# A change to a kernel

A Trainium2 kernel in Tile. Each change is traced through the code before it is run; then its result is given, and at the end why.

## The inputs

From the reference program:

~~~python
D_MODEL = 1024
BATCH = 1
SEQ = 512
DEPTH = 2
SSM_GROUP_CH = 16
SSM_GROUPS = D_MODEL // 32
SSM_WIDTH = SSM_GROUPS * SSM_GROUP_CH
SSM_STATE = 64
DT_MIN = 1e-3
DT_MAX = 1e-1
EIG_CLIP = 1e-4
HEAD_DIM = 64
ATTN_HEADS = D_MODEL // 128
ATTN_WIDTH = ATTN_HEADS * HEAD_DIM
Q_BLOCK = 128
N_IN = SSM_WIDTH + 3 * ATTN_WIDTH + ATTN_HEADS + 2 * D_MODEL
D_FF = ((8 * D_MODEL + 3 * 256 - 1) // (3 * 256)) * 256
N_MOD = 6
RMS_EPS = 1e-6
kernel_name = "hybrid_s5_fox_gated_block"
_drawn_inputs = setup_inputs
def setup_inputs(seed: int = 0) -> dict:
    key = jax.random.key(seed)
    ks = jax.random.split(key, 32)
    f32 = jnp.float32
    nrm = lambda k, shape, s: jax.random.normal(k, shape, f32) * s
    L, D, G, P, H = DEPTH, D_MODEL, SSM_GROUPS, SSM_STATE, SSM_GROUP_CH
    lam_im0 = jnp.pi * jnp.arange(P, dtype=f32)
    return {
        "x": nrm(ks[0], (BATCH, SEQ, D), 1.0),
        "c": nrm(ks[1], (BATCH, D), 1.0),
        "w_ada": nrm(ks[2], (L, D, N_MOD * D), 0.5 * D ** -0.5),
        "b_ada": nrm(ks[3], (L, N_MOD * D), 0.02),
        "g_pre_mix": 1.0 + nrm(ks[4], (L, D), 0.02),
        "g_post_mix": 1.0 + nrm(ks[5], (L, D), 0.02),
        "g_pre_ffn": 1.0 + nrm(ks[6], (L, D), 0.02),
        "g_post_ffn": 1.0 + nrm(ks[7], (L, D), 0.02),
        "w_in": nrm(ks[8], (L, D, N_IN), D ** -0.5),
        "lam_re": -0.5 + nrm(ks[9], (L, G, P), 0.01),
        "lam_im": lam_im0 + nrm(ks[10], (L, G, P), 0.01),
        "log_dt": jax.random.uniform(ks[11], (L, G), f32, math.log(DT_MIN), math.log(DT_MAX)),
        "b_re": nrm(ks[12], (L, G, P, H), (2 * H) ** -0.5),
        "b_im": nrm(ks[13], (L, G, P, H), (2 * H) ** -0.5),
        "c_re": nrm(ks[14], (L, G, H, P), (2 * P) ** -0.5),
        "c_im": nrm(ks[15], (L, G, H, P), (2 * P) ** -0.5),
        "d_skip": nrm(ks[16], (L, SSM_WIDTH), 1.0),
        "w_glu": nrm(ks[17], (L, SSM_WIDTH, SSM_WIDTH), SSM_WIDTH ** -0.5),
        "b_glu": nrm(ks[18], (L, SSM_WIDTH), 0.02),
        "b_f": jax.random.uniform(ks[19], (L, ATTN_HEADS), f32, 1.0, 5.0),
        "w_pa": nrm(ks[20], (L, SSM_WIDTH, D), SSM_WIDTH ** -0.5),
        "w_pb": nrm(ks[21], (L, ATTN_WIDTH, D), ATTN_WIDTH ** -0.5),
        "w_o": nrm(ks[22], (L, D, D), D ** -0.5),
        "w_ffn_gate": nrm(ks[23], (L, D, D_FF), D ** -0.5),
        "w_ffn_up": nrm(ks[24], (L, D, D_FF), D ** -0.5),
        "w_ffn_down": nrm(ks[25], (L, D_FF, D), D_FF ** -0.5),
    }
def setup_inputs(seed=0):
    import zlib
    import numpy as np
    out = dict(_drawn_inputs(seed))
    spreads = {}
    factors = {'g_pre_mix': 5.599,
     'g_post_mix': 6.293,
     'g_pre_ffn': 5.119,
     'g_post_ffn': 6.879,
     'lam_re': 64.0,
     'lam_im': 11.197,
     'log_dt': 15.536,
     'b_re': 20.527,
     'b_im': 20.955,
     'c_re': 20.299,
     'c_im': 18.779,
     'b_glu': 8.0}
    for name, (base, spread) in spreads.items():
        noise = np.random.default_rng([zlib.crc32(name.encode()), seed]).standard_normal(out[name].shape)
        drawn = base * np.exp(spread * noise) if base else spread * noise
        out[name] = __import__('jax').numpy.asarray(drawn.astype(out[name].dtype))
    for name, factor in factors.items():
        out[name] = (out[name] * factor).astype(out[name].dtype)
    return out
~~~

## The kernel

This version passes the check below. Parts that the changes do not touch are left out, as marked.

~~~python
import contextlib
import numpy as np
import concourse.bacc as bacc
import concourse.bass as bass
import concourse.tile as tile
from concourse import mybir
from concourse.bass_utils import run_bass_kernel_spmd
from concourse.masks import make_causal_mask, make_identity
F32 = mybir.dt.float32
F32R = mybir.dt.float32r
BF16 = mybir.dt.bfloat16
I32 = mybir.dt.int32
# ... lines 13 to 15 left out
L, S, D, FF = 2, 512, 1024, 2816
KT = D // 128
FT = FF // 128
H = 8
# ... lines 20 to 35 stand in the diff
        for e in list(self.side):
            if e[0] <= self.t:
                self.step(e)
    def wait(self, cond):
        while not cond():
            e = min(self.side, key=lambda e: e[0])
            self.t = max(self.t, e[0])
            self.step(e)
    def run(self, jobs, look=11.0, ring=3):
        i, ahead, held, got = 0, 0.0, 0, []
        for k, (cost, (_, n), prep, body) in enumerate(jobs):
            while i < len(jobs) and (i <= k or (ahead < look and held + jobs[i][1][0] <= ring)):
                c, (m, _), p, _ = jobs[i]
                got.append(p() if p else None)
                ahead += c
                held += m
                i += 1
            body(got.pop(0))
            ahead -= cost
            held -= n
            self.poll()
# ... lines 57 to 63 stand in the diff
        if kw.get("tile_position", (0, 0))[1]:
            W.t += 0.025
        else:
            W.t += n / 2400 * (1 if rhs.dtype != F32 else 2 if kw.get("is_transpose") else 4)
    with contextlib.ExitStack() as ctx:
        ctx.enter_context(tc.manual_schedule(engines={mybir.EngineType.PE}))
        cp = ctx.enter_context(tc.tile_pool(name="cp", bufs=1))
        wp = ctx.enter_context(tc.tile_pool(name="wp", bufs=2))
        bp = ctx.enter_context(tc.tile_pool(name="bp", bufs=1))
        qp = ctx.enter_context(tc.tile_pool(name="qp", bufs=11))
        tp = ctx.enter_context(tc.tile_pool(name="tp", bufs=4))
        sp = ctx.enter_context(tc.tile_pool(name="sp", bufs=4))
        pg = ctx.enter_context(tc.tile_pool(name="pg", bufs=4, space=PSUM))
        ps = ctx.enter_context(tc.tile_pool(name="ps", bufs=2, space=PSUM))
        def slot(i, dt=F32, name="b", shape=(128, 4, 512)):
            return bp.tile(list(shape), dt, tag=f"slot{i}", name=name)
        def quad(shape=(128, 2, 512), dt=F32, name="p"):
            return qp.tile(list(shape), dt, tag="quad", name=name)
        def tmp(shape=(128, 512), dt=F32, name="t"):
            return tp.tile(list(shape), dt, tag="tmp", name=name)
# ... lines 84 to 87 left out
        def gps(name="gp"):
            return pg.tile([128, 512], F32, tag="g", name=name)
# ... lines 90 to 92 left out
            return ps.tile([128, 512], F32, tag="s", name=name)
        xT = cp.tile([128, KT, S], F32, name="xT")
        vec = cp.tile([128, L, NV], F32, name="vec")
        lam = cp.tile([128, 3, L * NP], F32, name="lam")
# ... lines 97 to 104 stand in the diff
        identb = cp.tile([128, 128], BF16, name="identb")
        make_identity(nc, identb)
        maskb = cp.tile([128, 128], BF16, name="maskb")
# ... lines 108 to 115 stand in the diff
        modg = cp.tile([128, L, 4, 8], F32, name="modg")
        hbg = cp.tile([128, L, 4], F32, name="hbg")
        v.tensor_scalar(hbg, vec[:, :, VBG:VBG + 4], 0.5, None, ALU.mult)
        have = set()
        def derive(l, m, c0, c1):
            sl = mod[:, l, 8 * m + c0:8 * m + c1]
            def gv(at):
                return vec[:, l, at + c0:at + c1]
            if m == 1:
                v.scalar_tensor_tensor(modg[:, l, 0, c0:c1], sl, 1.0, gv(VG1), ALU.add, ALU.mult)
            elif m == 4:
                v.scalar_tensor_tensor(modg[:, l, 2, c0:c1], sl, 1.0, gv(VG3), ALU.add, ALU.mult)
# ... lines 128 to 133 left out
        def ada_first(q):
            p = mps("adap")
            for kh in range(2):
                w = slot(4 + (2 * q + kh) % 6, name="aw0", shape=(128, 4, 4, 128))
                nc.sync.dma_start(w, a["w_ada0"][q, kh])
                wv = w.rearrange("p k m (j i) -> p k j m i", j=4)
                for k in range(4):
                    kt = 4 * kh + k
                    for j in range(4):
                        mm(p[32 * j:32 * j + 32, 0:128], cond[:, kt:kt + 1].to_broadcast([128, 32]),
                           wv[:, k, j], start=(kt == 0), stop=(kt == KT - 1), tile_position=(0, 32 * j))
            tr = tmp([128, 2, 2, 32], name="adat")
            v.transpose(tr.rearrange("p a b c -> p (a b c)"), p[:, 0:128])
            for m in range(2):
                c0, c1 = 2 * q, 2 * q + 2
                v.tensor_tensor(mod[:, 0, 8 * m + c0:8 * m + c1], tr[:, m, :, 0],
                                vec[:, 0, 8 * m + c0:8 * m + c1], ALU.add)
                derive(0, m, c0, c1)
        def ada_later(ns, pace):
            for n in ns:
                l, m = divmod(n, 6)
                for hf in range(2):
                    acc = sp.tile([128, 512], F32, tag="acc", name="acc", bufs=1)
                    for q in range(4):
                        w = wp.tile([128, 1024], F32, tag="wraw", name="aw", bufs=3)
                        nc.sync.dma_start(w, a["w_ada"][n - 2, hf, q])
                        for i in range(2):
# ... lines 161 to 164 left out
                            else:
                                v.scalar_tensor_tensor(acc, wk, cond[:, kt:kt + 1], acc, ALU.mult, ALU.add)
                        yield pace if q < 3 else pace + 2.0
                    p = aps("adap")
                    av = acc.rearrange("p (m j i) -> p m j i", m=4, j=4)
                    for j in range(4):
                        mm(p[32 * j:32 * j + 32, 0:128], ones, av[:, :, j, :], start=True, stop=True,
                           tile_position=(0, 32 * j))
                    tr = tmp([128, 128], name="adat")
                    v.transpose(tr, p[:, 0:128])
                    c0, c1 = 4 * hf, 4 * hf + 4
                    v.tensor_tensor(mod[:, l, 8 * m + c0:8 * m + c1],
# ... lines 177 to 191 stand in the diff
        def at_slot(i):
            t = slot(i, F32R, "kept", (128, 2, 1024))
            return t[:, 0], t[:, 1]
        ALL = slice(0, 512)
        HALF = (slice(0, 256), slice(256, 512))
        def gemm(p, w, xs, kts, off=0, first=True, last=True, cs=ALL):
            hi, lo = w
            n = len(kts)
            for i, kt in enumerate(kts):
                c = off + 128 * i
                xh, xl = (x[:, cs] for x in xs(kt))
                mm(p[:, cs], hi[:, c:c + 128], xh, start=(first and i == 0), stop=False)
# ... lines 204 to 212 left out
        def rms_sums(sqs, n):
            nt = n // 128
            p = mps("ssp")
            for t in range(nt):
                for i, sq in enumerate(sqs):
                    mm(p[:, t:t + 1], sq[:, 128 * t:128 * t + 128], ones[:, 0:1],
                       start=(i == 0), stop=(i == len(sqs) - 1))
                    W.t += 0.2
            m, y, t1, t2 = (sp.tile([128, nt], F32, tag=x, name=x, bufs=2) for x in ("nm", "ny", "nt", "nu"))
            yi = sp.tile([128, nt], I32, tag="nyi", name="nyi", bufs=2)
            v.tensor_scalar(m, p[:, 0:nt], 1.0 / D, 1e-6, ALU.mult, ALU.add)
            v.tensor_scalar(yi, m.bitcast(I32), 1, None, ALU.arith_shift_right)
            v.tensor_scalar(yi, yi, -1, 0x5f3759df, ALU.mult, ALU.add)
            g0 = yi.bitcast(F32)
            v.tensor_tensor(t1, g0, g0, ALU.mult)
            v.tensor_tensor(t1, t1, m, ALU.mult)
            v.scalar_tensor_tensor(t2, t1, -10.0 / 3, t1, ALU.add, ALU.mult)
            v.scalar_tensor_tensor(y, t2, 5.0, g0, ALU.add, ALU.mult)
            v.scalar_tensor_tensor(t1, y, 0.375 * 0.375, y, ALU.mult, ALU.mult)
            v.tensor_tensor(t1, t1, m, ALU.mult)
            v.scalar_tensor_tensor(y, t1, -3.0, y, ALU.add, ALU.mult)
            f = -0.5 * 0.375
            return y, f
        def rms_bcast(yf, n):
            y, f = yf
            q = mps("rbp")
            for t in range(n // 128):
                mm(q[:, 128 * t:128 * t + 128], y[:, t:t + 1].to_broadcast([128, 128]), ident,
                   start=True, stop=True)
            rb = half("rb") if n == 256 else tmp(name="rb")
            sc.mul(rb, q[:, 0:n], f)
# ... lines 244 to 255 stand in the diff
        def h_pair(l, which, hs, rb, j, cs):
            gi, si = (0, 0) if which == 0 else (2, 24)
            n = cs.stop - cs.start
            if n > 256:
                w = [tmp([128, n], name="hw") for _ in range(2)]
                for i in range(2):
                    v.tensor_tensor(w[i], xT[:, 2 * j + i, cs], rb, ALU.mult)
            else:
                t = ch("hw")
                w = [t[:, 0], t[:, 1]]
                v.tensor_tensor(t, xT[:, 2 * j:2 * j + 2, cs], rb.unsqueeze(1).to_broadcast([128, 2, n]), ALU.mult)
            hi, lo = (x[j // 2][:, 2 * (j % 2):2 * (j % 2) + 2, cs] for x in hs)
            for i in range(2):
                k = 2 * j + i
                v.tensor_scalar(w[i], w[i], modg[:, l, gi, k:k + 1], mod[:, l, si + k:si + k + 1],
                                ALU.mult, ALU.add)
# ... lines 272 to 278 stand in the diff
        class Next:
            def __init__(self, r):
                self.r, self.hs, self.made = r, None, [0, 0]
            def ready(self, hf, j=4):
                W.wait(lambda: self.made[hf] >= j)
# ... lines 284 to 290 stand in the diff
            if not last:
                sq = ch("sq")
            for j in range(4):
                t = ys[j // 2][:, 2 * (j % 2):2 * (j % 2) + 2, cs]
                xs = xT[:, 2 * j:2 * j + 2, cs]
# ... lines 296 to 299 left out
                elif j == 0:
                    sc.activation(sq, xs, AF.Square)
                else:
                    t = ch("sqt")
                    sc.activation(t, xs, AF.Square)
# ... lines 305 to 312 stand in the diff
                nxt.hs = new_h(nxt.r)
            nl, nw = (l, 1) if which == 0 else (l + 1, 0)
            need = {(nl, 3 * nw), (nl, 3 * nw + 1)}
            while not need <= have:
                yield 1.0
            for j in range(4):
                h_pair(nl, nw, nxt.hs, rb, j, cs)
                nxt.made[hf] = j + 1
                yield 1.9
        def y_tile(l, which, ys, acc, p, m, k, cs):
            gi = 1 if which == 0 else 3
# ... lines 324 to 334 stand in the diff
        def sm():
            t, n = bank
            bank[1] = n + 1
            return t[n % 64 // 32][:, n % 32]
# ... lines 339 to 342 left out
        def TS(x, s1, op0, s2=None, op1=None):
            o = sm()
            if op1 is None:
# ... lines 346 to 371 left out
        def cmul(xr, xi, yr, yi):
            re = TT(TT(xr, yr, ALU.mult), TT(xi, yi, ALU.mult), ALU.subtract)
            im = TT(TT(xr, yi, ALU.mult), TT(xi, yr, ALU.mult), ALU.add)
# ... lines 375 to 386 left out
        def ssm_small():
# ... lines 388 to 406 left out
            sq = held[:, 4]
# ... lines 408 to 419 left out
            c0 = TS(p, 1.0, ALU.add)
# ... lines 421 to 427 left out
            for k, (x, y) in ((1, (0, 0)), (2, (1, 0)), (3, (1, 1))):
                re, im = cmul(lp[x][0], lp[x][1], lp[y][0], lp[y][1])
# ... lines 430 to 441 left out
            re, im = cmul(br, lp[0][1], gr, gi)
# ... lines 443 to 456 left out
        def rotate(e, tab, ph, n, npr):
            sh = [128, 2, npr, n]
            pb = [x.unsqueeze(1).unsqueeze(3).to_broadcast(sh) for x in ph]
            xy = quad([128, 2, 2, npr, n], name="rt")
            x, y = xy[:, 0], xy[:, 1]
            src = tab[:, :, :, 0:n]
            e.tensor_tensor(x, src, pb[0], ALU.mult)
            e.tensor_tensor(y, src, pb[1], ALU.mult)
            e.tensor_tensor(tab[:, 0, :, n:2 * n], x[:, 0], y[:, 1], ALU.subtract)
            e.tensor_tensor(tab[:, 1, :, n:2 * n], x[:, 1], y[:, 0], ALU.add)
        def ssm_quarter(l, q, st):
            ps4 = slice(NP * l + 4 * q, NP * l + 4 * q + 4)
            C = quad([128, 1024], name="C")
            bc = C[:, 0:256].rearrange("p (k a b) -> p k a b", k=4, a=4)
# ... lines 471 to 477 stand in the diff
            def pmul(e, w, pw, pn, n, re, im, k0):
                sh = [128, 4, n, 16]
                wb = [w[:, i].unsqueeze(2).to_broadcast(sh) for i in range(2)]
                pb = [x[:, ps4].unsqueeze(3).to_broadcast(sh) for x in pw]
                qb = [x[:, ps4].unsqueeze(3).to_broadcast(sh) for x in pn]
                xy = quad([128, 4, 4, n, 16], name="pm")
# ... lines 484 to 503 left out
            G = quad([128, 2, 4, 4, 2, 16], name="G")
# ... lines 505 to 510 left out
            T = quad([128, 2, 4, 128], name="T")
# ... lines 512 to 514 left out
            yield WAIT["b"]
            blt = quad([128, 2, 4, 128], name="blt")
            for i in range(2):
                p = mps("bltp")
                for j in range(4):
                    mm(p[:, 128 * j:128 * j + 128], B[:, i, j].rearrange("p a b c -> p (a b c)"),
                       ident, is_transpose=True, start=True, stop=True)
# ... lines 522 to 543 stand in the diff
            S_ = []
            for i in range(2):
                p = aps("sp")
                for j in range(4):
                    mm(p[:, 128 * j:128 * j + 128], blt[:, i, j], U[:, 4 * q + j], start=True, stop=True)
                S_.append(p)
            tq = [T[:, i].rearrange("p a b -> p (a b)") for i in range(2)]
            w, x = quad(name="w"), quad(name="rx")
# ... lines 552 to 595 left out
        def u_chunks(st, un, u_slot):
            U = slot(u_slot, name="U", shape=(128, NP, 128))
            for q in range(4):
                p = mps("utp")
                for j in range(4):
                    mm(p[:, 128 * j:128 * j + 128], un[:, 4 * q + j].rearrange("p a b -> p (a b)"),
                       ident, is_transpose=True, start=True, stop=True)
# ... lines 603 to 608 left out
        def job(cost, n, prep, body):
            jobs.append((cost, (n, n) if isinstance(n, int) else n, prep, body))
# ... lines 611 to 649 left out
        def forget(l, st, fw):
            p = gps("fp")
            for kt in range(KT):
                xh, xl = st["hx"](kt)
                mm(p, fw[:, kt], xh, start=(kt == 0), stop=False)
                mm(p, fw[:, kt], xl, start=False, stop=(kt == KT - 1))
            fa, fb, fc = (tmp([8, 512], name=n) for n in ("fa", "fb", "fc"))
            sc.activation(fb, p[32:40, :], AF.Identity, bias=vec[32:40, l, VBF:VBF + 1])
            v.tensor_tensor(fa, p[0:8, :], fb, ALU.add)
            v.scalar_tensor_tensor(fb, fa, -1.0, fa, ALU.mult, ALU.max)
            sc.activation(fb, fb, AF.Exp, scale=-1.0)
            sc.activation(fb, fb, AF.Ln, bias=1.0)
            v.tensor_scalar(fa, fa, 0.0, None, ALU.min)
# ... lines 663 to 672 stand in the diff
            v.tensor_tensor(fw[:, :, 32:40], fraw, fw[:, :, 0:8].bitcast(F32), ALU.subtract)
            return fw
        def attention(st):
            qs, ks, vs = st["q"], st["k"], st["v"]
# ... lines 677 to 699 stand in the diff
                    g.tensor_scalar(sx[:, e, 0:n], sx[:, e, 0:n], rr, 0.0, ALU.mult, ALU.add)
                return sx
            def turn(i, sx):
                n = 128 * (i + 1)
                pt = quad(name="pt")
                for e in range(2):
                    tps = mps("tps")
                    for j in range(i + 1):
                        mm(tps[:, 128 * j:128 * j + 128], sx[:, e, 128 * j:128 * j + 128], ident,
                           is_transpose=True, start=True, stop=True)
                    sc.copy(pt[:, e, 0:n], tps[:, 0:n])
                return pt
            def output(hp, i, pt):
                if i == 0:
                    ah.append(quad(dt=F32R, name="ah"))
                o = gps("ops")
                for j in range(i + 1):
                    for e in range(2):
                        h = 2 * hp + e
                        mm(o[64 * e:64 * e + 64, 0:128], vs[:, j, 64 * h:64 * h + 64],
                           pt[:, e, 128 * j:128 * j + 128], start=(j == 0), stop=(j == i),
                           tile_position=(0, 64 * e))
                cs = slice(128 * i, 128 * i + 128)
                split_x(ah[hp][:, 0, cs], ah[hp][:, 1, cs], o[:, 0:128])
            todo = [(hp, i) for hp in range(H // 2) for i in range(4)]
# ... lines 725 to 753 stand in the diff
                def body(w, m=m):
                    p = gps("qkp")
                    gemm(p, w, st["hx"], range(KT))
                    qk_evac(st, m, p, ALL)
                job(5.2, 1, lambda m=m: unit(qk_src(l, m)), body)
            def v_evac(p):
                st["v"] = slot(R[6], name="v")
                for t in range(4):
                    sc.copy(st["v"][:, t], p[t])
            tok_jobs(a["w_v"][l], st, lambda x, t: x[:, 128 * t:128 * t + 128], v_evac)
            job(3.5, 0, lambda: f_weights(l), lambda fw: forget(l, st, fw))
            ma = []
            def ga_body(w, m):
# ... lines 767 to 769 left out
                if m >= 4:
                    ma.append(tp.tile([128, 512], F32, tag="ch", name="ma", bufs=4))
# ... lines 772 to 777 left out
            def glu(ws):
# ... lines 779 to 782 left out
                for kt in range(4):
                    W.wait(lambda: st["nz"] > kt)
# ... lines 785 to 793 left out
                for m in range(4):
                    t = tmp(name="glu")
                    sc.activation(t, p[m], AF.Tanh, bias=hbg[:, l, m:m + 1], scale=0.5)
                    v.scalar_tensor_tensor(t, t, 1.0, z[:, m], ALU.add, ALU.mult)
                    sc.mul(yh[m], t, 0.5)
                    v.scalar_tensor_tensor(yl[m], t, 0.5, yh[m].bitcast(F32), ALU.mult, ALU.subtract)
                st["glu"] = True
            job(10.4, 2, lambda: [unit(a["w_glu"][l, i]) for i in range(2)], glu)
            def pa_body(w, m0):
                for i in range(2):
                    p = gps("pap")
# ... lines 805 to 810 stand in the diff
                    t = slot(R[8 + m // 4], name="sg")
                    sgs.extend(t[:, i] for i in range(4))
                p = gps("gbp")
                gemm(p, w, st["hx"], range(KT))
                sc.activation(sgs[m], p, AF.Tanh, scale=0.5)
            for m in range(KT):
                job(5.2, 1, lambda m=m: unit(a["w_gb"][l, m]), lambda w, m=m: gb_body(w, m))
                if m == 0:
                    for i in range(4):
                        job(5.2, 1, lambda i=i: unit(a["w_pa"][l, i]), lambda w, i=i: pa_body(w, 2 * i))
            ms = []
            def pb_body(w, m0):
                W.wait(lambda: "att" in st)
# ... lines 824 to 827 left out
                for m in (m0, m0 + 1):
# ... lines 829 to 833 left out
                    hi, lo = kpair(ms)(m)
                    sc.mul(hi, t, 0.5)
                    v.scalar_tensor_tensor(lo, t, 0.5, hi.bitcast(F32), ALU.mult, ALU.subtract)
            for i in range(4):
                job(5.2, 1, lambda i=i: unit(a["w_pb"][l, i]), lambda w, i=i: pb_body(w, 2 * i))
            o_st = {}
            def wo_end(p, hf, m, k, end):
                y_tile(l, 0, o_st["y"], o_st["acc"], p, m, k, HALF[hf])
                if end:
                    W.add(finish(l, 0, o_st["y"], o_st["acc"], hf, nxt), WAIT["y"])
# ... lines 844 to 851 stand in the diff
                        o_st[m] = ws[m]
                        gemm(p[m], [x[:, 128 * k0:] for x in ws[m]], kpair(ms), range(k0, k1),
                             first=(k0 == 0), last=(k1 == KT), cs=HALF[0])
                for m in range(4):
                    wo_end(p[m], 0, m, m, False)
            def wo_body(w, hf, m, k, end):
                if hf == 0:
                    o_st[m] = w
                p = gps("wop")
# ... lines 861 to 867 stand in the diff
            for k, m in enumerate((1, 0, 5, 3, 2, 6, 4, 7)):
                job(2.6, 0, None, lambda _, k=k, m=m: wo_body(None, 1, m, k, k == 7))
        def ffn_jobs(l, R, prev, nxt):
            act = {}
# ... lines 872 to 881 stand in the diff
                sc.activation(t, pa[:, cs], AF.Silu)
                return t
            def joined(f, t, pb, cs):
                t2 = tmp([128, cs.stop - cs.start], name="actf")
# ... lines 886 to 888 left out
            def pair_first(ws, hf):
                cs = HALF[hf]
                if hf == 0:
                    kept[0], kept[1] = ws[0:2], ws[2:4]
# ... lines 893 to 895 left out
                for j in range(4):
# ... lines 897 to 902 left out
                    W.poll()
                for f in range(2):
                    joined(f, silu(p[f][0], cs), p[f][1], cs)
            def one(f, ws, cs):
                pa = gps("gtp")
                gemm(pa, ws[0], hx, range(KT), cs=cs)
                t = silu(pa, cs)
                pb = gps("upp")
                gemm(pb, ws[1], hx, range(KT), cs=cs)
                joined(f, t, pb, cs)
# ... lines 913 to 928 stand in the diff
            def gate(w, f):
                p = gps("gtp")
                gemm(p, w, hx, range(KT))
                box[f] = silu(p, ALL)
                if f == 6 and l == 0:
                    W.add(ada_later(range(5, 12), 3.6))
            def up(w, f):
                new_act(f)
                p = gps("upp")
                gemm(p, w, hx, range(KT))
                joined(f, box.pop(f), p, ALL)
            d_st = {}
            def ax(kt):
                return act[kt][:, 0], act[kt][:, 1]
            def d_unit(m, k0, k1, at=None):
                return unit(a["w_down"][l, m, :, 128 * k0:128 * k1], 128 * (k1 - k0), at=at)
            def down_first(w, m):
                if m == 0:
                    d_st["y"] = [slot(R[4 + j], name="y") for j in range(2)]
# ... lines 948 to 954 stand in the diff
                        job(5.2, 1, lambda m=m: d_unit(m, 0, 8), lambda w, m=m: down_first(w, m))
                job(5.2, 1, lambda f=f: unit(a["w_up"][l, f]), lambda w, f=f: up(w, f))
            cuts = [(8, 15), (15, 22)]
# ... lines 958 to 964 stand in the diff
                gemm(box["p"], w, ax, range(k0, k1), first=(i == 0), last=(i == 1), cs=cs)
                if i == 1:
                    y_tile(l, 1, d_st["y"], d_st["acc"], box["p"], m, k, cs)
            for m in range(4):
                for i in range(2):
                    job(4.5, 1, lambda m=m, i=i: d_unit(m, *cuts[i]), lambda w, m=m, i=i: down(w, m, i, m, ALL))
# ... lines 971 to 984 left out
        def first_jobs(l, R, prev, st):
# ... lines 986 to 1000 left out
            def body(w, hf, m):
# ... lines 1002 to 1005 left out
                p = gps("qkp")
                gemm(p, kept[m], st["hx"], range(KT), cs=HALF[hf])
                qk_evac(st, m, p, HALF[hf])
            def w_unit(m):
                return unit(qk_src(l, m), at=at_slot(R[m]) if m > 5 else None if m == 2 else at_quads(), lo_eng=g)
            for hf in range(2):
                job(10.4, ((1, 0), (0, 1))[hf], None if hf else lambda: [w_unit(m) for m in range(4)],
                    lambda ws, hf=hf: first4(ws, hf))
                for m in range(4, 8):
# ... lines 1015 to 1038 stand in the diff
        done = 0
        for l in range(L):
            if l:
                st = {"hx": lambda kt, n=nxt: kpair(n.hs)(kt)}
                first_jobs(l, R, nxt, st)
                done = 8
            nxt = Next(R[6:10])
            mix_jobs(l, R, st, done, nxt)
            prev, nxt = nxt, Next(R[6:10])
            ffn_jobs(l, R, prev, nxt)
            R = R[6:10] + R[0:6]
        W.run(jobs)
        W.wait(lambda: not W.side)
def pack(inp):
# ... lines 1053 to 1084 left out
    o["w_o"] = tiles(f["w_o"])
# ... lines 1086 to 1088 left out
    vec = np.zeros((128, L, NV), np.float32)
    def cols(at, w):
        n = w.shape[1] // 128
        vec[:, :, at:at + n] = w.reshape(L, n, 128).transpose(2, 0, 1)
    cols(VB_ADA, f["b_ada"])
    cols(VG1, f["g_pre_mix"])
    cols(VG2, f["g_post_mix"])
    cols(VG3, f["g_pre_ffn"])
# ... lines 1097 to 1105 stand in the diff
        w = np.moveaxis(w, (2, 3), (0, 1))
        return w.reshape((128,) + w.shape[2:])
    ld = np.broadcast_to(f["log_dt"][:, :, None], (L, 32, 64))
    o["lam"] = np.ascontiguousarray(
        np.stack([gs(f["lam_re"]), gs(f["lam_im"]), gs(ld)], 1).reshape(128, 3, L * NP))
    bc = [gs(f["b_re"]), gs(f["b_im"]), gs(f["c_re"].transpose(0, 1, 3, 2)), gs(f["c_im"].transpose(0, 1, 3, 2))]
    bc = np.stack(bc, 2).reshape(128, L, 4, 4, 4, 16).transpose(0, 1, 3, 2, 4, 5)
    o["bc"] = np.ascontiguousarray(bc)
# ... lines 1114 to 1128 left out
~~~

## The check

Each version is built for the chip and then run in the instruction-level simulator with its race detector on. The run must end, and the outputs must be finite and agree with the reference within bounds. A version can fail by a data race, a semaphore race, a deadlock, NaN or inf, wrong values, a read of memory that it has not written, or a refusal by the build. The simulator fills memory that was never written with NaN and refuses most reads of bytes that still belong to an earlier tile. Tile gives a tile its slot at its first write; tiles of one tag take their slots in the order in which the code first writes them, while other ready work may be reordered; a deadlock over slots is found when the kernel is built.

## Change 1, to the kernel above

~~~diff
--- before.py
+++ after.py
@@ -20,16 +20,18 @@
 NP = 16
 ROUND = 12582912.0
 VB_ADA, VG1, VG2, VG3, VG4, VBG, VBF, VD = 0, 48, 56, 64, 72, 80, 84, 85
-NV = 101
+NV = 89
 class Weave:
-    def __init__(self):
+    def __init__(self, tc):
+        self.tc = tc
         self.t = 0.0
         self.side = []
-    def add(self, gen, delay=0.0):
-        self.side.append([self.t + delay, gen])
+    def add(self, gen, delay=0.0, lift=0):
+        self.side.append([self.t + delay, gen, lift])
     def step(self, e):
         try:
-            e[0] = self.t + next(e[1])
+            with self.tc.high_priority(offset=e[2]) if e[2] else contextlib.nullcontext():
+                e[0] = self.t + next(e[1])
         except StopIteration:
             self.side.remove(e)
     def poll(self):
@@ -57,7 +59,7 @@
 def trunk(tc, a, out, dbg=None):
     nc = tc.nc
     v, g, sc, te = nc.vector, nc.gpsimd, nc.scalar, nc.tensor
-    W = Weave()
+    W = Weave(tc)
     def mm(o, lhsT, rhs, **kw):
         te.matmul(o, lhsT, rhs, **kw)
         n = rhs.free_size()
@@ -97,8 +99,8 @@
         cc = cp.tile([128, KT], F32, name="cc")
         nc.sync.dma_start(cc, a["c"])
         nc.sync.dma_start(lam, a["lam"])
-        nc.sync.dma_start(xT[:, 0:4], a["x"][:, 0:4])
-        nc.sync.dma_start(xT[:, 4:8], a["x"][:, 4:8])
+        for j in range(4):
+            nc.sync.dma_start(xT[:, 2 * j:2 * j + 2], a["x"][:, 2 * j:2 * j + 2])
         nc.sync.dma_start(vec, a["vec"])
         ident = cp.tile([128, 128], F32, name="ident")
         make_identity(nc, ident)
@@ -108,8 +110,10 @@
         make_causal_mask(nc, maskb, 1e30)
         ones = cp.tile([128, 32], F32, name="ones")
         g.memset(ones, 1.0)
-        zero = cp.tile([128, 96], F32, name="zero")
-        g.memset(zero, 0.0)
+        eye4 = cp.tile([128, 128], F32, name="eye4")
+        g.memset(eye4, 0.0)
+        for j in range(4):
+            g.tensor_copy(eye4[32 * j:32 * j + 32, 0:32], ident[32 * j:32 * j + 32, 32 * j:32 * j + 32])
         cond = cp.tile([128, KT], F32, name="cond")
         sc.activation(cond, cc, AF.Silu)
         mod = cp.tile([128, L, 48], F32, name="mod")
@@ -177,15 +181,18 @@
                                     tr.rearrange("p (m r) -> p m r", r=32)[:, :, 0],
                                     vec[:, l, 8 * m + c0:8 * m + c1], ALU.add)
                     derive(l, m, c0, c1)
-        def unit(src, n=1024, at=None, lo_eng=None):
+        def unit(src, n=1024, at=None, lo_eng=None, pin=False):
             raw = wp.tile([128, 1024], F32, tag="wraw", name="wraw", bufs=3)
             nc.sync.dma_start(raw[:, 0:n], src)
             if at is None:
                 w = wp.tile([128, 2, 1024], F32R, tag="wpair", name="wpair", bufs=3)
                 at = w[:, 0], w[:, 1]
             hi, lo = (x[:, 0:n] for x in at)
-            sc.copy(hi, raw[:, 0:n])
-            (lo_eng or v).tensor_tensor(lo, raw[:, 0:n], hi.bitcast(F32), ALU.subtract)
+            i = sc.copy(hi, raw[:, 0:n])
+            j = (lo_eng or v).tensor_tensor(lo, raw[:, 0:n], hi.bitcast(F32), ALU.subtract)
+            if pin:
+                tc.keep_in_program_order(i)
+                tc.keep_in_program_order(j)
             return hi, lo
         def at_quads():
             return quad([128, 1024], F32R, "khi"), quad([128, 1024], F32R, "klo")
@@ -244,12 +251,12 @@
             return rb
         def add_sq(acc, src, k, e=None):
             n = src.shape[-1]
-            if k < 2:
-                sc.activation(acc[k], src, AF.Square)
+            if k == 0:
+                sc.activation(acc, src, AF.Square)
             else:
                 t = half("sqt") if n == 256 else tmp(name="sqt")
                 sc.activation(t, src, AF.Square)
-                (e or g).tensor_tensor(acc[k % 2], acc[k % 2], t, ALU.add)
+                (e or g).tensor_tensor(acc, acc, t, ALU.add)
         def new_h(r):
             t = [slot(i, F32R, "h") for i in r]
             return [t[0], t[2]], [t[1], t[3]]
@@ -272,7 +279,8 @@
             if n > 256:
                 for i in range(2):
                     sc.copy(hi[:, i], w[i])
-                    v.tensor_tensor(lo[:, i], w[i], hi[:, i].bitcast(F32), ALU.subtract)
+                    ins = v.tensor_tensor(lo[:, i], w[i], hi[:, i].bitcast(F32), ALU.subtract)
+                return ins.ins
             else:
                 sc.copy(hi, t)
                 v.tensor_tensor(lo, t, hi.bitcast(F32), ALU.subtract)
@@ -284,7 +292,8 @@
         def finish(l, which, ys, acc, hf, nxt):
             cs = HALF[hf]
             last = (l, which) == (L - 1, 1)
-            yf = rms_sums([x[:, cs] for x in acc], 256)
+            with tc.high_priority(offset=300):
+                yf = rms_sums([acc[:, cs]], 256)
             yield 3.0
             rb = rms_bcast(yf, 256)
             rb2 = rb.unsqueeze(1).to_broadcast([128, 2, 256])
@@ -305,8 +314,10 @@
                     v.tensor_tensor(sq, sq, t, ALU.add)
             if last:
                 return
+            v.tensor_tensor(sq[:, 0], sq[:, 0], sq[:, 1], ALU.add)
             yield WAIT["f"]
-            yf = rms_sums([sq[:, 0], sq[:, 1]], 256)
+            with tc.high_priority(offset=300):
+                yf = rms_sums([sq[:, 0]], 256)
             yield 3.0
             rb = rms_bcast(yf, 256)
             if nxt.hs is None:
@@ -324,11 +335,11 @@
             if which:
                 o = ys[m // 4][:, m % 4, cs]
                 v.tensor_tensor(o, p[:, cs], o, ALU.add)
-                add_sq([x[:, cs] for x in acc], o, k, v if cs is not ALL else None)
+                add_sq(acc[:, cs], o, k, v if cs is not ALL else None)
                 sc.activation(o, o, AF.Copy, scale=modg[:, l, gi, m:m + 1])
                 return
             sc.activation(ys[m // 4][:, m % 4, cs], p[:, cs], AF.Copy, scale=modg[:, l, gi, m:m + 1])
-            add_sq([x[:, cs] for x in acc], p[:, cs], k, v if k > 5 else None)
+            add_sq(acc[:, cs], p[:, cs], k, v if k > 5 else None)
         def small(name):
             return cp.tile([128, L * NP], F32, name=name)
         bank = []
@@ -471,7 +482,7 @@
             b0 = C[:, 256:512].rearrange("p (k a g b) -> p k a g b", k=2, a=4, g=2)
             cxy = C[:, 512:768].rearrange("p (i k a b) -> p i k a b", i=2, k=2, a=4)
             cf = C[:, 768:896].rearrange("p (k a b) -> p k a b", k=2, a=4)
-            g.dma_start(bc, a["bc"][:, l, q])
+            nc.sync.dma_start(bc, a["bc"][:, l, q])
             def halves(tile, k0, k1):
                 for h in range(2):
                     yield slice(64 * h, 64 * h + 64), tile[64 * h:64 * h + 64, :, k0:k1, h, :]
@@ -522,22 +533,18 @@
                 sc.copy(blt[:, i].rearrange("p a b -> p (a b)"), p)
             yield WAIT["g"]
             M = quad([128, 2, 4, 128], name="M")
+            g.memset(M[:, 0], 0.0)
             p = mps("mtp")
-            for j in range(4):
-                c0 = 128 * j
-                for i in range(1, 4):
-                    mm(p[32 * i:32 * i + 32, c0:c0 + 32 * i], zero[:, 0:32], zero[:, 0:32 * i],
-                       start=True, stop=True, tile_position=(0, 32 * i))
-                for im in range(2):
-                    for i in range(4):
-                        mm(p[32 * i:32 * i + 32, c0 + 32 * i:c0 + 128],
-                           b0[:, im, j].rearrange("p b c -> p (b c)"),
-                           G[:, im, j, 0:4 - i].rearrange("p a b c -> p (a b c)"),
-                           start=(im == 0), stop=(im == 1), tile_position=(0, 32 * i))
-            for j in range(4):
-                at = VD + 4 * q + j
-                v.scalar_tensor_tensor(M[:, 0, j], ident, vec[:, l, at:at + 1], p[:, 128 * j:128 * j + 128],
-                                       ALU.mult, ALU.add)
+            for im in range(2):
+                for j in range(4):
+                    mm(p[32 * j:32 * j + 32, 0:128], b0[:, im, j].rearrange("p b c -> p (b c)"),
+                       G[:, im, j].rearrange("p a b c -> p (a b c)"), start=(im == 0), stop=(im == 1),
+                       tile_position=(0, 32 * j))
+            row = C[:, 896:1024]
+            v.scalar_tensor_tensor(row, eye4, vec[:, l, VD + q:VD + q + 1], p[:, 0:128], ALU.mult, ALU.add)
+            for r in range(4):
+                for j in range(4):
+                    sc.copy(M[32 * r:32 * r + 32, 0, j, 32 * r:128], row[32 * j:32 * j + 32, 0:128 - 32 * r])
             while "U" not in st:
                 yield 0.5
             U = st["U"]
@@ -663,10 +670,10 @@
             v.tensor_tensor(fa, fa, fb, ALU.subtract)
             v.tensor_tensor_scan(fc, ones[0:8, 0:1].to_broadcast([8, 512]), fa, 0.0, ALU.mult, ALU.add)
             st["cum"] = tc.dram_tile([8, 512], F32, name=f"cumd{l}")
-            g.dma_start(st["cum"], fc)
+            nc.sync.dma_start(st["cum"], fc)
         def f_weights(l):
             fraw = sp.tile([128, KT, 8], F32, tag="fraw", name="fraw", bufs=1)
-            g.dma_start(fraw, a["w_f"][l])
+            nc.sync.dma_start(fraw, a["w_f"][l])
             fw = wp.tile([128, KT, 128], F32R, tag="wraw", name="fw", bufs=3)
             g.memset(fw.bitcast(F32), 0.0)
             sc.copy(fw[:, :, 0:8], fraw)
@@ -677,23 +684,39 @@
             ah = st["ah"] = []
             cbs = {}
             def decay(hp):
-                cb = cbs[hp] = quad(name="cb")
+                cb = cbs[hp] = [tmp(name="cb") for _ in range(2)]
                 for e in range(2):
-                    g.dma_start(cb[:, e], st["cum"][2 * hp + e:2 * hp + e + 1, :].to_broadcast([128, 512]))
+                    nc.sync.dma_start(cb[e], st["cum"][2 * hp + e:2 * hp + e + 1, :].to_broadcast([128, 512]))
+            qk_of = {}
+            def split_heads(hp):
+                qq, kk = quad(dt=F32R, name="qq"), quad(dt=F32R, name="kk")
+                hl = quad(dt=F32R, name="kh")
+                kh, kl = hl[:, 0], hl[:, 1]
+                sc.copy(kh, ks[:, hp])
+                v.tensor_tensor(kl, ks[:, hp], kh.bitcast(F32), ALU.subtract)
+                for e in range(2):
+                    own, other = (slice(64 * x, 64 * x + 64) for x in (e, 1 - e))
+                    sc.copy(qq[own, e], qs[own, hp])
+                    v.tensor_tensor(qq[other, e], qs[own, hp], qq[own, e].bitcast(F32), ALU.subtract)
+                    sc.copy(kk[own, e], kh[own].bitcast(F32))
+                    g.tensor_copy(kk[other, e], kh[own])
+                qk_of[hp] = qq, kk, kl
             def scores(hp, i):
                 n = 128 * (i + 1)
                 cb = cbs[hp]
+                qq, kk, kl = qk_of[hp]
                 sx = quad(name="sx")
                 ss = [aps("sps") for _ in range(2)]
+                w, cs = max(n, 256), slice(128 * i, 128 * i + 128)
                 for e in range(2):
-                    rows = slice(64 * e, 64 * e + 64)
-                    mm(ss[e][:, 0:n], qs[rows, hp, 128 * i:128 * i + 128], ks[rows, hp, 0:n], start=True, stop=False,
-                       tile_position=(64 * e, 0))
+                    own = slice(64 * e, 64 * e + 64)
+                    mm(ss[e][:, 0:w], qq[:, e, cs], kk[:, e, 0:w], start=True, stop=False)
+                    mm(ss[e][:, 0:w], qq[own, e, cs], kl[own, 0:w], start=False, stop=False)
                 for e in range(2):
                     s = ss[e]
                     mm(s[:, n - 128:n], identb, maskb, start=False, stop=True)
                     mn, rs, rr = (sp.tile([128, 1], F32, tag=t, name=t) for t in ("mn", "rs", "rr"))
-                    v.tensor_tensor_reduce(sx[:, e, 0:n], s[:, 0:n], cb[:, e, 0:n], 1.0, 3.0e38,
+                    v.tensor_tensor_reduce(sx[:, e, 0:n], s[:, 0:n], cb[e][:, 0:n], 1.0, 3.0e38,
                                            ALU.add, ALU.min, mn)
                     sc.activation(sx[:, e, 0:n], sx[:, e, 0:n], AF.Exp, scale=-1.0, bias=mn, accum_out=rs)
                     v.reciprocal(rr, rs)
@@ -725,29 +748,36 @@
             todo.reverse()
             ts, os_ = [], []
             free = W.t
+            coming = None
             decay(0)
+            split_heads(0)
             yield 4.0
             while todo or ts or os_:
                 now = W.t
+                deep = 2 if "pa" in st else 1
+                if coming and (deep > 1 or todo[-1][0] == coming == 1):
+                    decay(coming)
+                    split_heads(coming)
+                    free, coming = max(free, now + WAIT["h"]), None
                 if os_ and os_[0][0] <= now and "glu" in st:
                     _, b, pt = os_.pop(0)
                     output(*b, pt)
-                elif ts and ts[0][0] <= now and len(os_) < 2:
+                elif ts and ts[0][0] <= now and len(os_) < deep:
                     _, b, sx = ts.pop(0)
                     pt = turn(b[1], sx)
                     os_.append((W.t + WAIT["o"], b, pt))
-                elif todo and free <= now and len(ts) < 2:
+                elif todo and todo[-1][0] in qk_of and free <= now and len(ts) < 2:
                     b = todo.pop()
                     sx = scores(*b)
                     ts.append((W.t + WAIT["t"] + 0.4 * b[1], b, sx))
                     free = W.t + WAIT["s"]
-                    if b[1] == 2 and b[0] < 3:
-                        decay(b[0] + 1)
+                    if b[1] >= 2 and b[0] < 3 and b[0] + 1 not in qk_of:
+                        coming = b[0] + 1
                 else:
-                    due = [x[0] for x in os_[:1]] + [x[0] for x in ts[:1] if len(os_) < 2]
+                    due = [x[0] for x in os_[:1]] + [x[0] for x in ts[:1] if len(os_) < deep]
                     if todo and len(ts) < 2:
                         due.append(free)
-                    yield max(min(due) - now, 0.2)
+                    yield max(min(due) - now, 0.2) if due else 0.2
             st["att"] = True
         def mix_jobs(l, R, st, done, nxt):
             for m in range(done, 8):
@@ -805,6 +835,8 @@
                     gemm(p, w, lambda kt: (yh[kt], yl[kt]), range(4), off=512 * i)
                     o = ma[m0 + i]
                     v.scalar_tensor_tensor(o, o, 1.0, p, ALU.add, ALU.mult)
+                if m0 == 6:
+                    st["pa"] = True
             sgs = []
             def gb_body(w, m):
                 if m % 4 == 0:
@@ -844,8 +876,7 @@
             def wo_four(ws):
                 W.wait(lambda: (l, 2) in have)
                 o_st["y"] = [slot(R[4 + i], name="y") for i in range(2)]
-                t = quad(name="sq")
-                o_st["acc"] = t[:, 0], t[:, 1]
+                o_st["acc"] = tmp(name="sq")
                 p = [gps("wop") for _ in range(4)]
                 for k0, k1 in ((0, 6), (6, 8)):
                     for m in range(4):
@@ -861,7 +892,8 @@
                 gemm(p, o_st[m], kpair(ms), range(KT), cs=HALF[hf])
                 wo_end(p, hf, m, k, end)
             def wo_unit(m):
-                return unit(a["w_o"][l, m], at=at_slot(R[{0: 6, 2: 8, 5: 7, 6: 9}[m]]) if m in (0, 2, 5, 6) else at_quads(), lo_eng=g)
+                return unit(a["w_o"][l, m], at=at_slot(R[{0: 6, 2: 8, 5: 7, 6: 9}[m]]) if m in (0, 2, 5, 6) else at_quads(),
+                            lo_eng=g if m in (1, 3) else v)
             job(10.4, 0, lambda: [wo_unit(m) for m in range(4)], wo_four)
             for m in range(4, 8):
                 job(2.6, 0, lambda m=m: wo_unit(m), lambda w, m=m: wo_body(w, 0, m, m, m == 7))
@@ -872,10 +904,12 @@
             def hx(kt):
                 return kpair(prev.hs)(kt)
             def new_act(f):
-                if f >= 16:
+                if f == 4 or f >= 16:
                     act[f] = quad(dt=F32R, name="act")
-                elif f % 2 == 0:
-                    t = slot(R[f % 8 // 2], F32R, "act", (128, 2, 2, 512))
+                    return
+                n = f if f < 4 else f - 1 if f < 8 else f - 8
+                if n % 2 == 0:
+                    t = slot(R[n // 2], F32R, "act", (128, 2, 2, 512))
                     act[f], act[f + 1] = t[:, 0], t[:, 1]
             def silu(pa, cs):
                 t = tmp([128, cs.stop - cs.start], name="sil")
@@ -913,16 +947,20 @@
             def kept_one(f, ws, hf):
                 if hf == 0:
                     kept[f] = ws
+                    if f == 4:
+                        new_act(f)
                 one(f, kept[f], HALF[hf])
             def gu(f, at):
-                return [unit(a[w][l, f], at=at[i]() if at[i] else None, lo_eng=g)
+                return [unit(a[w][l, f], at=at[i]() if at[i] else None, lo_eng=(g, v)[i])
                         for i, w in enumerate(("w_gate", "w_up"))]
             def in_r(i):
                 return lambda: at_slot(R[i])
             job(10.4, (1, 0), lambda: gu(0, [at_quads, at_quads]) + gu(1, [at_quads, None]), lambda ws: pair_first(ws, 0))
+            job(5.2, (2, 0), lambda: gu(4, [None, None]), lambda ws: kept_one(4, ws, 0))
             job(5.2, 0, lambda: gu(2, [at_quads, at_quads]), lambda ws: kept_one(2, ws, 0))
             job(5.2, 0, lambda: gu(3, [in_r(2), in_r(3)]), lambda ws: kept_one(3, ws, 0))
             job(10.4, (0, 1), None, lambda _: pair_first(None, 1))
+            job(5.2, (0, 2), None, lambda _: kept_one(4, None, 1))
             job(5.2, 0, None, lambda _: kept_one(2, None, 1))
             job(5.2, 0, None, lambda _: kept_one(3, None, 1))
             box = {}
@@ -948,7 +986,7 @@
                 p = gps("dnp")
                 gemm(p, w, ax, range(8))
                 sc.copy(d_st["y"][m // 4][:, m % 4], p)
-            for f in range(4, FT):
+            for f in range(5, FT):
                 job(5.2, 1, lambda f=f: unit(a["w_gate"][l, f]), lambda w, f=f: gate(w, f))
                 if f == 8:
                     for m in range(KT):
@@ -958,7 +996,7 @@
             def down(w, m, i, k, cs):
                 if (m, i) == (0, 0):
                     W.wait(lambda: (l, 5) in have)
-                    d_st["acc"] = [tmp(name="sq") for _ in range(2)]
+                    d_st["acc"] = tmp(name="sq")
                 if i == 0:
                     box["p"] = gps("dnp")
                 k0, k1 = cuts[i]
@@ -1015,24 +1053,40 @@
                     job(2.6, 0, None if hf else lambda m=m: w_unit(m), lambda w, hf=hf, m=m: body(w, hf, m))
             job(0.0, 0, None, lambda _: start_ssm(l, R, st))
             tok_jobs(a["w_u"][l], st, chunk_cols, lambda p: u_done(st, R, p))
-        WAIT = {"y": 2.0, "f": 7.5, "b": 9.0, "g": 2.0, "x": 12.0, "z": 1.8, "s": 1.5, "t": 2.8, "o": 2.2}
+        WARM = [34]
+        SSMQ = 0
+        WAIT = {"h": 6.0, "y": 2.0, "f": 7.5, "b": 9.0, "g": 2.0, "x": 12.0, "z": 1.8, "s": 4.2, "t": 3.2, "o": 2.2}
         R = list(range(10))
         st = {}
+        p = gps("warm")
+        for _ in range(WARM[0]):
+            mm(p[:, 0:128], ident, ident, start=True, stop=True)
         acc = [tmp(name="sq") for _ in range(2)]
         for k in range(KT):
-            add_sq(acc, xT[:, k], k, v)
-        rb = rms_bcast(rms_sums(acc, 512), 512)
+            e = k % 2
+            t = acc[e] if k < 2 else tmp(name="sqt")
+            if e and k < 7:
+                v.tensor_tensor(t, xT[:, k], xT[:, k], ALU.mult)
+            else:
+                sc.activation(t, xT[:, k], AF.Square)
+            if k >= 2:
+                v.tensor_tensor(acc[e], acc[e], t, ALU.add)
+        v.tensor_tensor(acc[0], acc[0], acc[1], ALU.add)
+        yf = rms_sums(acc[0:1], 512)
+        ada_first(0)
+        rb = rms_bcast(yf, 512)
         hs = new_h(R[0:4])
         st["hx"] = kpair(hs)
         pu = [gps("tokp") for _ in range(4)]
-        ada_first(0)
         for q in range(4):
-            h_pair(0, 0, hs, rb, q, ALL)
-            w = unit(a["w_u"][0, q])
+            ins = h_pair(0, 0, hs, rb, q, ALL)
+            if q == SSMQ:
+                with tc.issue_after(ins):
+                    ssm_small()
+            w = unit(a["w_u"][0, q], lo_eng=g)
             if q < 3:
                 ada_first(q + 1)
             tok_part(pu, w, st["hx"], q, chunk_cols)
-        ssm_small()
         u_done(st, R, pu)
         start_ssm(0, R, st)
         st["q"], st["k"] = slot(R[4], name="q"), slot(R[5], name="k")
@@ -1097,9 +1151,7 @@
     cols(VG4, f["g_post_ffn"])
     cols(VBG, f["b_glu"])
     vec[32:40, :, VBF] = f["b_f"].T
-    d = f["d_skip"].reshape(L, NP, 32).transpose(2, 0, 1)
-    for j in range(4):
-        vec[32 * j:32 * j + 32, :, VD:VD + NP] = d
+    cols(VD, f["d_skip"])
     o["vec"] = vec
     def gs(w):
         w = w.reshape((L, NP, 2, 64) + w.shape[3:])
~~~

### Trace

1. Hunks in order.
- `NV` 101→89; `Weave` gains `tc` and `lift`.
- `xT` loads in four DMAs. `zero` is replaced by `eye4`, built on GpSimd from `ident`.
- `unit` gains `pin`. `add_sq`, `finish` and `y_tile` use one accumulator. `h_pair` returns `ins.ins`.
- The `bc`, `cum`, `fraw` and `cb` DMAs move from GpSimd to the sync queue.
- `M` is built from four column-tile matmuls, `row = C[:, 896:1024]` and 16 ScalarE copies.
- Attention: `cb` becomes two `tmp` tiles; new `split_heads` takes three `quad` tiles; new score matmuls; new loop with `deep` and `coming`.
- `st["pa"]`; accumulators move to one `tmp`; `lo_eng` choices.
- FFN: f=4 joins the kept set, `act[4]` is a `quad`, the loop starts at 5.
- Start: warm-up matmuls, new squares, `ssm_small` moved, `d_skip` packed by `cols`.

2. Sizes. `VD=85`, and `cols` gives 512/128 = 4 columns, so 89 = `NV`. `vec[p, l, VD+q] = d[128q+p]`. Pair 4q+j owns channels 128q+32j onward, which lie on partitions 32j..32j+31. That agrees with the new layout.

3. `eye4`. The memset covers all bytes. Each copy has the same partitions 32j..32j+31 in and out. `ident` is written before this point. Starts 0/32/64/96 with 32 partitions are legal.

4. `M`. The old block was `M[32i+a, j, 32k+b] = K_j[a, lag k-i, b]` for k≥i, zero below, plus `d` on the diagonal.
- New: `p[32j+a, 32·lag+b] = K_j`, and `row` adds `d` where lag=0 and b=a.
- The copy `M[32r:32r+32, 0, j, 32r:128] <- row[32j:32j+32, 0:128-32r]` gives lag k−r. For r=3, j=0 it writes columns 96:128 from 0:32. The memset zeroes the rest.
- Each j has its own quadrant. The Trainium skill, "PSUM — Partial Sum Buffer", states that `first_mm` clears bits per bank and written quadrant, so the four groups are independent.
- `cf` ends at column 896, so `row` overlaps nothing. The removed zero matmuls fed only the old `p`.

5. `split_heads`, operand partitions. The line is `v.tensor_tensor(qq[other, e], qs[own, hp], qq[own, e].bitcast(F32), subtract)`. Both inputs start on `own`; only the output is shifted by 64. The quadrant hazard concerns the two inputs, which match.
- `g.tensor_copy(kk[other, e], kh[own])`: for e=0 it reads partitions 0–63 and writes 64–127 on GpSimd. The Trainium skill, "GPSIMD Engine Reference", says core k works on partitions 16k..16k+15 for ordinary compute. Is a shifted copy refused? The skill states no refusal of a copy whose start partitions differ. This stays an open risk of H, not a finding.
- Both e=0 and e=1 write both halves of `qq[:, e]` and `kk[:, e]`, all 512 columns.

6. Score arithmetic. The first matmul contracts 128 rows: q_hi·k_hi on `own` plus q_lo·k_hi on `other`. The second adds q_hi·k_lo over `own`. Both operands of the second start at partition 64e.
- For i=0, w=256 and n=128: the extra columns read written data, and the reduce reads only 0:128.
- The mask matmul lands on columns n−128:n, whose bits are set.
- `ss[0]` and `ss[1]` are separate tiles. Within one tile a full-row matmul is followed by a 64-row matmul that accumulates into the same columns. The PSUM page warns about different row tiles of one tiling mode writing one bank. Here rows 0:128 and `own` overlap in the array, unlike disjoint row tiles, and the old code also followed a 64-row matmul with a 128-row one. A residual risk of B remains.

7. Attention loop order. `todo.pop()` gives (0,0)…(3,3).
- After (0,2), `coming=1`; `todo[-1]` is (0,3), so unless `deep>1` nothing fires.
- After (0,3), `todo[-1][0]==1==coming`, so the split for head pair 1 runs.
- After (1,2), `coming=2`, which needs `"pa"`. (1,3) still scores. After that, `todo[-1][0] in qk_of` is false and the loop yields at least 0.2 per turn.
- Does anything wait on attention before `"pa"` is set? The `pa_body` jobs follow `gb_body(0)` and precede `pb_body`, the one that holds `W.wait(lambda: "att" in st)`. No tracing loop results.
- With `coming` set, `todo` is non-empty: after (2,3), (3,·) remain.

8. `tmp` slots (4). `cb` holds two per head pair until that pair's last `scores`.
- With `deep>1`, `decay(hp+1)` is traced after (hp,2), while `cb(hp)` still serves (hp,3). All four slots are then held.
- Does (hp,3) need a `tmp`? `scores` takes `quad`, `aps` and `sp` tiles. A `pb_body` temporary comes only after `"att"`. `gb_body` prints no `tmp`.
- The case of `decay(1)` without `"pa"` comes after (0,3), so `cb(0)` has its last reader already traced.
- With `cb(0)` live, `glu` takes one `tmp` per m, each released by its own ops. Two free slots suffice.
- `forget` takes three `tmp` tiles, but `decay` reads its result, so they come earlier.
- The definitions of `half` and `ch` are left out.

9. `quad` slots (11). Before `"pa"`: qk 3, `ts` 2, `os_` 1, `ah` up to 2, which is 8; at the split for pair 1 the first three have their readers traced. After `"pa"`: 6+2+2+up to 4 `ah` could reach 14 at worst.
- At the split for pair 3, after (2,2): qk(2) 3, qk(3) 3, `ah` 2–3, `ts` ≤2, `os_` ≤2, up to 13.
- `sx` and `pt` release once turned or output. `turn` needs a new `pt`, and TensorE runs in program order, so an over-full pool can cycle.
- The occupancy depends on `W.t`. The delay `WAIT["s"]=4.2` against t≈3.2–4.4 and o=2.2 keeps about one `sx` and one `pt` live: 6+3+2 = 11. That fits, with no slack.

10. Sync queue. The `cb` load waits for a `tmp` slot and for `cum`; weight loads share the queue. Tile orders `cum` as a `dram_tile`. No DMA moved here casts: all are F32 to F32.

11. FFN slots. f=0..3 use R0, R1. f=5 has n=4, so R2 holds 5 and 6. f=7 has n=6, so R3 holds 7 and 8. At f=8, n=0 and R0 is rebound to `act[8]`, `act[9]`.
- `new_act(8)` runs in `up`, after the `down_first` jobs, which read `act[0..7]`. The second half of R3 is unused.
- Then 10/11→R1, 12/13→R2, 14/15→R3. `act[4]` is created in `kept_one`.
- Ring counts: (1,0)+(2,0) hold 3 `wpair` slots of 3, released by (0,1) and (0,2). `gate(5)` is prepared only once `held+1<=3`.

12. Start. `acc` holds two `tmp` slots and two rotate. The `xT` squares cover k=0..7. `ada_first(0)` takes `tr`, then `rb` and two `w` tiles, as before. The warm-up tile is never read. `finish` adds `sq[:,1]` into `sq[:,0]` before summing.

13. Weighing. Indices and values close throughout. The open risks, in order, are the partition-shifted GpSimd copy (H), the full `quad` and `tmp` pools during attention (D), and the mixed-row score matmuls (B). None follows with certainty from the printed lines. The riskiest new access is `g.tensor_copy(kk[other, e], kh[own])`, whose source is written first by `sc.copy(kh, ks[:, hp])`. The forecast is a pass.

Verdict before the run: it passes the check (chance of passing: 62 in 100).

### Result

The version passed the check.

## Why change 1 passed

A near version deadlocked:

~~~text
DeadlockException: Deadlock detected!
Tile kh_3101 (needed by I-3102, InstTensorCopy from kernel.py::694) is waiting for a slot of tag 'tmp' of pool 'tp' (bufs=4); all of that tag's slots are held by cb_2883, cb_2884, cb_3095, cb_3096.
Tile wpair_3209 (needed by I-3210, InstTensorCopy from kernel.py::191) is waiting for a slot of tag 'wpair' (without tag= or offset=, a tile's tag is its name) of pool 'wp' (bufs=3); all of that tag's slots are held by wpair_2971, wpair_3047, wpair_3134.
[cut]
~~~

From that version to this one:

~~~diff
--- before.py
+++ after.py
@@ -691,5 +691,6 @@
             def split_heads(hp):
                 qq, kk = quad(dt=F32R, name="qq"), quad(dt=F32R, name="kk")
-                kl, kh = ks[:, hp].bitcast(F32R), tmp(name="kh", dt=F32R)
+                hl = quad(dt=F32R, name="kh")
+                kh, kl = hl[:, 0], hl[:, 1]
                 sc.copy(kh, ks[:, hp])
                 v.tensor_tensor(kl, ks[:, hp], kh.bitcast(F32), ALU.subtract)
~~~

The deciding place is the `tmp` tag, which has four slots (`tp`, `bufs=4`). `decay` now takes two per head pair: `cb = cbs[hp] = [tmp(name="cb") for _ in range(2)]`. Once `"pa" in st`, `decay(coming)` and `split_heads(coming)` can be traced after `scores(hp, 2)`, while the older `cb` pair is still to be read by `scores(hp, 3)`. All four slots then hold `cb`.

The rule: tiles of one tag get their slots in written order, and a slot frees only after its tile's last access.

In the near version `split_heads` asked for a fifth, `tmp(name="kh", dt=F32R)`. The message shows this: `kh_3101` waits for a `tmp` slot held by `cb_2883, cb_2884, cb_3095, cb_3096`. The message is cut before the cycle closes. Likely the ScalarE copy into `kh` stands ahead of work that `scores(hp, 3)` needs, so the older pair is never released. The `wpair_3209` wait is likely a consequence.

The line `hl = quad(dt=F32R, name="kh")` puts `kh` and `kl` in the 11-slot `quad` tag, so no printed line of `attention` between `decay(coming)` and that last `scores` takes a `tmp`; `split_x`, which `output` calls, is left out. The run shows that the `quad` demand fits. The partition-shifted `g.tensor_copy(kk[other, e], kh[own])` passed in the simulator; on a chip it is not run.

The trace in hindsight. Step 8 decided it: it counted four `cb` slots held and found no `tmp` in `scores`. Step 9 counted `kh` among three `quad` tiles.

Step 1 is false in "four column-tile matmuls": the loops over `im` and `j` issue eight, two for each of four column tiles.

Step 12 is false in "then `rb` and two `w` tiles, as before": before, `rb` was made ahead of `ada_first(0)`; the change swapped them.

Step 9's "6+3+2 = 11" was a timing guess. Its count of 8 before `"pa"` left out the quads of `glu`, of which `pa_body` still reads `yh` and `yl`. Step 8 rested on the left-out `half`, `ch` and part of `ga_body`.

The result settles, for build and simulator, the pool fit, the shifted GpSimd copy and the mixed-row score matmuls; the chip is not run.

To carry over. When a prefetch for the next trip is traced before the last reader of the current trip's tiles, count both trips' tiles against the tag's `bufs`. Where they fill the tag, check that nothing traced between the prefetch and that last reader takes another slot of it.
